# A change to a kernel

A Trainium2 kernel in Tile for eight cores. Each change is traced through the code before it is run; then its result is given, and at the end why.

## The inputs

From the reference program:

~~~python
D_MODEL = 1024
BATCH = 1
SEQ = 512
DEPTH = 1
CHUNK = 64
EPS = 1e-6
LRU_WIDTH = D_MODEL
LRU_HEADS = 8
LRU_HEAD_DIM = LRU_WIDTH // LRU_HEADS
LRU_CONV = 4
LRU_C = 8.0
CONV_WIDTH = D_MODEL
CONV_GROUPS = 8
CONV_K = 3
N_BRANCHES = 2
IN_COLS = 2 * LRU_WIDTH + 3 * CONV_WIDTH + N_BRANCHES * D_MODEL
PEER_HEADS = 8
PEER_NKEYS = 128
PEER_N = PEER_NKEYS * PEER_NKEYS
PEER_DKEY = 256
PEER_HALF = PEER_DKEY // 2
PEER_TOPK = 16
PEER_BLOCK = 128
kernel_name = "hybrid_rglru_shortconv_peer"
_drawn_inputs = setup_float32
def setup_float32(seed: int = 0) -> dict:
    key = jax.random.key(0)
    ks = jax.random.split(key, 20)
    f = jnp.float32
    L = DEPTH
    def nrm(k, shape, scale):
        return jax.random.normal(k, shape, f) * scale
    x = nrm(ks[0], (BATCH, SEQ, D_MODEL), 1.0)
    norm1_g = 1.0 + nrm(ks[1], (L, D_MODEL), 0.02)
    w_in = nrm(ks[2], (L, D_MODEL, IN_COLS), D_MODEL ** -0.5)
    conv_a_w = nrm(ks[3], (L, LRU_CONV, LRU_WIDTH), LRU_CONV ** -0.5)
    conv_a_b = nrm(ks[4], (L, LRU_WIDTH), 0.01)
    w_a = nrm(ks[5], (L, LRU_HEADS, LRU_HEAD_DIM, LRU_HEAD_DIM), LRU_HEAD_DIM ** -0.5)
    b_a = nrm(ks[6], (L, LRU_WIDTH), 0.01)
    w_x = nrm(ks[7], (L, LRU_HEADS, LRU_HEAD_DIM, LRU_HEAD_DIM), LRU_HEAD_DIM ** -0.5)
    b_x = nrm(ks[8], (L, LRU_WIDTH), 0.01)
    a_init = jax.random.uniform(ks[9], (L, LRU_WIDTH), f, 0.9, 0.999)
    sig = a_init ** (1.0 / LRU_C)
    lru_lambda = jnp.log(sig) - jnp.log1p(-sig)
    conv_b_w = nrm(ks[10], (L, CONV_K, CONV_WIDTH), CONV_K ** -0.5)
    w_out = nrm(ks[11], (L, D_MODEL, D_MODEL), D_MODEL ** -0.5)
    norm2_g = 1.0 + nrm(ks[12], (L, D_MODEL), 0.02)
    peer_wq = nrm(ks[13], (L, D_MODEL, PEER_HEADS * PEER_DKEY), D_MODEL ** -0.5)
    peer_subkeys = nrm(ks[14], (L, PEER_HEADS, 2, PEER_NKEYS, PEER_HALF), PEER_HALF ** -0.5)
    peer_u = nrm(ks[15], (L, PEER_N, D_MODEL), D_MODEL ** -0.5)
    peer_v = nrm(ks[16], (L, PEER_N, D_MODEL), PEER_HEADS ** -0.5)
    final_g = 1.0 + nrm(ks[17], (D_MODEL,), 0.02)
    return {"x": x, "norm1_g": norm1_g, "w_in": w_in, "conv_a_w": conv_a_w, "conv_a_b": conv_a_b,
            "w_a": w_a, "b_a": b_a, "w_x": w_x, "b_x": b_x, "lru_lambda": lru_lambda,
            "conv_b_w": conv_b_w, "w_out": w_out, "norm2_g": norm2_g, "peer_wq": peer_wq,
            "peer_subkeys": peer_subkeys, "peer_u": peer_u, "peer_v": peer_v, "final_g": final_g}
def setup_float32(seed=0):
    import zlib
    import numpy as np
    out = dict(_drawn_inputs(seed))
    spreads = {}
    factors = {'b_a': 51.297, 'b_x': 38.198, 'final_g': 8.238}
    for name, (base, spread) in spreads.items():
        noise = np.random.default_rng([zlib.crc32(name.encode()), seed]).standard_normal(out[name].shape)
        drawn = base * np.exp(spread * noise) if base else spread * noise
        out[name] = __import__('jax').numpy.asarray(drawn.astype(out[name].dtype))
    for name, factor in factors.items():
        out[name] = (out[name] * factor).astype(out[name].dtype)
    return out
def setup_inputs():
    return {k: jnp.asarray(v).astype(jnp.bfloat16) for k, v in setup_float32(0).items()}
~~~

## The kernel

This version passes the check below.

~~~python
from concourse import mybir
import concourse.bass as bass
from concourse.masks import make_identity
BF = mybir.dt.bfloat16
F32 = mybir.dt.float32
U32 = mybir.dt.uint32
A = mybir.AluOpType
AF = mybir.ActivationFunctionType
AX = mybir.AxisListType
GROUPS = [list(range(8))]
EPS = 1e-6
def input_shard_spec():
    a = ("core_a", "core_b", "hbm")
    return {
        "conv_a_w": (None, None, a),
        "conv_a_b": (None, a),
        "w_a": (None, a, None, None),
        "b_a": (None, a),
        "w_x": (None, a, None, None),
        "b_x": (None, a),
        "lru_lambda": (None, a),
        "conv_b_w": (None, None, a),
        "peer_wq": (None, None, a),
        "peer_subkeys": (None, a, None, None, None),
        "peer_u": (None, a, None),
        "peer_v": (None, a, None),
    }
def kernel(tc, ins, outs):
    nc = tc.nc
    pid = nc.sync.partition_id()
    out = outs[0][0]
    E = mybir.EngineType
    with tc.sbuf_pool(name="sb", bufs=1) as sb, tc.psum_pool(name="ps", bufs=1) as ps:
        mgr = [sb.tile([128, 8, 32], BF, name=f"mgr{h}") for h in range(2)]
        xall = [sb.tile([128, 8, 8, 32], BF, name=f"xall{h}") for h in range(2)]
        pk = [sb.tile([128, 96], BF, name=f"pk{h}") for h in range(2)]
        gt = [sb.tile([128, 8, 256], BF, name=f"gt{m}") for m in range(4)]
        orx = [sb.tile([128, 1024], BF, name=f"orx{m}") for m in range(4)]
        fin = [sb.tile([128, 1024], BF, name=f"fin{m}") for m in range(4)]
        shared = [t[:] for t in mgr + xall + pk + gt + orx + fin]
        with tc.collective(replica_groups=GROUPS, shared_outs=shared, sems=18) as cc:
            sems = list(cc.sems)
            def send(dst, src, **how):
                sem = sems.pop(0)
                inc = cc.remote_dma_broadcast_einops(dst, src, remote_sem=sem, **how)
                cc.wait_inc(sem, inc, acquire=[dst])
            K = dict(tc=tc, nc=nc, ins=ins, out=out, sb=sb, ps=ps, pid=pid, send=send, mgr=mgr,
                     xall=xall, pk=pk, gt=gt, orx=orx, fin=fin)
            with tc.manual_schedule(engines={E.PE, E.DVE, E.Activation, E.SP, E.Pool}):
                with tc.sbuf_pool(name="arena", bufs=1) as arena:
                    body(arena=arena, **K)
def rstd(nc, sb, nhalf, ms, p, name):
    r = sb.tile([128, 1], F32, name=name)
    nc.gpsimd.tensor_tensor(out=r[0:p], in0=ms, in1=nhalf[0:p, 0:1], op=A.pow)
    return r
class At:
    def __init__(self, arena, offset):
        self.arena, self.offset = arena, offset
    def tile(self, shape, dtype, name, bufs=1):
        n = {BF: 2, F32: 4, U32: 4}[dtype]
        for s in shape[1:]:
            n *= s
        n = (n + 31) // 32 * 32
        if not hasattr(self, "seen"):
            self.seen = {}
        if name not in self.seen:
            self.seen[name] = self.offset
            self.offset += n * bufs
        return self.arena.tile(shape, dtype, name=name, bufs=bufs, offset=self.seen[name])
def body(*, tc, nc, ins, out, sb, arena, ps, pid, send, mgr, xall, pk, gt, orx, fin):
    V, S, T, P = nc.vector, nc.scalar, nc.tensor, nc.gpsimd
    ld = nc.sync.dma_start
    a_x, a_w, a_v, ea = At(arena, 0), At(arena, 16384), At(arena, 30720), At(arena, 63488)
    def mm_tile(name="mm", bufs=4):
        return ps.tile([128, 512], F32, name=name, bufs=bufs)
    def tp_tile():
        return ps.tile([128, 8, 128], BF, name="tp", bufs=2)
    lam = ea.tile([1, 128], BF, name="lam")
    nc.scalar.dma_start(out=lam[:], in_=ins["lru_lambda"][:, :])
    g1r = ea.tile([1, 1024], BF, name="g1r")
    nc.scalar.dma_start(out=g1r[:], in_=ins["norm1_g"][0:1, :])
    x = a_x.tile([128, 4, 1024], BF, name="x")
    xsrc = ins["x"][0].rearrange("(m p) d -> m p d", p=128)
    win = a_w.tile([128, 8, 7, 128], BF, name="win")
    wsrc = ins["w_in"][0].rearrange("(k p) (s c) -> s p k c", p=128, s=7)
    def ld_x(m):
        ld(out=x[:, m], in_=xsrc[m])
    def ld_w(s):
        ld(out=win[:, :, s], in_=wsrc[s][:, :, bass.ds(pid * 128, 128)])
    ld_x(0)
    ld_x(1)
    ld_w(0)
    ld_w(1)
    wa = ea.tile([128, 2, 128], BF, name="wa")
    ld(out=wa[:, 0], in_=ins["w_a"][0, 0])
    ld(out=wa[:, 1], in_=ins["w_x"][0, 0])
    ld_w(4)
    ld_x(2)
    ld_w(2)
    ld_x(3)
    for s in (3, 5, 6):
        ld_w(s)
    wout = a_v.tile([128, 8, 1024], BF, name="wout")
    wo_src = ins["w_out"][0].rearrange("(k p) d -> p k d", p=128)
    for q in range(4):
        ld(out=wout[:, 2 * q : 2 * q + 2], in_=wo_src[:, 2 * q : 2 * q + 2])
    xo = ea.tile([64, 1024], BF, name="xo")
    for m in range(4):
        ld(out=xo[m * 16 : m * 16 + 16], in_=ins["x"][0][bass.ds(pid * 16 + m * 128, 16), :])
    usrc = ins["peer_u"][0].rearrange("(e j) d -> j e d", j=128)
    ur = {}
    wq = sb.tile([128, 8, 256], BF, name="wq")
    def ld_u(e):
        ur[e] = a_v.tile([128, 2, 1024], BF, name="ur", bufs=4)
        ld(out=ur[e][:], in_=usrc[:, 2 * e : 2 * e + 2])
    ld_u(0)
    ld_u(1)
    ld(out=wq[:], in_=ins["peer_wq"][0].rearrange("(k p) c -> p k c", p=128))
    sk = ea.tile([128, 2, 128], BF, name="sk")
    ld(out=sk[:], in_=ins["peer_subkeys"][0, 0].rearrange("h n k -> n h k"))
    ld_u(2)
    ld_u(3)
    rows = ea.tile([18, 128], BF, name="rows")
    ident = sb.tile([128, 128], BF, name="ident")
    make_identity(nc, ident[:])
    nhalf = sb.tile([128, 1], F32, name="nhalf")
    P.memset(nhalf[:], -0.5)
    P.dma_start(out=rows[0:4], in_=ins["conv_a_w"][0])
    P.dma_start(out=rows[4:5], in_=ins["conv_a_b"][:, :])
    P.dma_start(out=rows[5:6], in_=ins["b_a"][:, :])
    P.dma_start(out=rows[6:7], in_=ins["b_x"][:, :])
    P.dma_start(out=rows[7:10], in_=ins["conv_b_w"][0])
    P.dma_start(out=rows[10:18], in_=ins["norm2_g"][0].rearrange("(k p) -> k p", p=128))
    onesb = sb.tile([128, 128], BF, name="onesb")
    V.memset(onesb[:], 1.0)
    onesf = sb.tile([32, 128], F32, name="onesf")
    V.memset(onesf[:], 1.0)
    xap = ea.tile([128, 515], BF, name="xap")
    V.memset(xap[:, 0:3], 0.0)
    cvp = ea.tile([128, 514], BF, name="cvp")
    V.memset(cvp[:, 0:2], 0.0)
    lt = mm_tile()
    T.matmul(lt[:, 0:1], lhsT=lam[:], rhs=onesb[0:1, 0:1], start=True, stop=True)
    sp = ea.tile([128, 1], F32, name="sp")
    S.activation(sp[:], lt[:, 0:1], AF.Softplus, scale=-1.0)
    c4 = ea.tile([128, 1], F32, name="c4")
    V.tensor_scalar(out=c4[:], in0=sp[:], scalar1=-4.0, scalar2=None, op0=A.mult)
    g1 = ea.tile([128, 1024], BF, name="g1")
    for d in range(2):
        gp = mm_tile()
        T.matmul(gp[:], lhsT=onesb[0:1, :], rhs=g1r[:, d * 512 : d * 512 + 512], start=True,
                 stop=True)
        V.tensor_copy(g1[:, d * 512 : d * 512 + 512], gp[:])
    wt = mm_tile("va", 2)
    for _ in range(24):
        T.matmul(wt[:, 0:128], lhsT=onesb[:], rhs=onesb[:], start=True, stop=True)
    warm = ea.tile([128, 1], F32, name="warm")
    S.activation(warm[:], sp[:], AF.Exp, scale=-1.0)
    ss = ea.tile([128, 4], F32, name="ss")
    mse = ea.tile([128, 4], F32, name="mse")
    xT = a_x.tile([128, 8, 512], BF, name="xT")
    junk = ea.tile([128, 1024], BF, name="junk")
    xn, r1 = {}, {}
    def squares(m):
        S.activation(junk[:], x[:, m], AF.Square, accum_out=ss[:, m : m + 1])
        P.tensor_scalar(out=mse[:, m : m + 1], in0=ss[:, m : m + 1], scalar1=1.0 / 1024,
                        scalar2=EPS, op0=A.mult, op1=A.add)
        r1[m] = rstd(nc, ea, nhalf, mse[:, m : m + 1], 128, f"r1{m}")
    def scale(m):
        xn[m] = ea.tile([128, 1024], BF, name="xn", bufs=2)
        for d in (0, 512):
            V.scalar_tensor_tensor(out=xn[m][:, d : d + 512], in0=x[:, m, d : d + 512],
                                   scalar=r1[m][:], in1=g1[:, d : d + 512], op0=A.mult,
                                   op1=A.mult)
    def flip(m, eng):
        for d in (0, 4):
            tp = tp_tile()
            for k in range(4):
                T.transpose(tp[:, k], xn[m][:, (d + k) * 128 : (d + k) * 128 + 128], ident[:])
            dst = xT[:, d : d + 4, m * 128 : m * 128 + 128]
            (V.tensor_copy if eng is V else S.copy)(dst, tp[:, 0:4])
    def proj(s, h, acc):
        for k in range(8):
            T.matmul(acc, lhsT=win[:, k, s], rhs=xT[:, k, h * 256 : h * 256 + 256], start=k == 0,
                     stop=k == 7)
    def f32t(name):
        return ea.tile([128, 256], F32, name=name, bufs=1)
    def bft(name):
        return ea.tile([128, 256], BF, name=name, bufs=1)
    vec = sb.tile([128, 18], F32, name="vec")
    hb = ea.tile([128, 2], F32, name="hb")
    dg = ea.tile([128, 7, 128], BF, name="dg")
    def vectors():
        vt = tp_tile()
        T.transpose(vt[:, 0, 0:18], rows[:], ident[0:18, 0:18])
        V.tensor_copy(vec[:], vt[:, 0, 0:18])
        for q, col in enumerate((0, 1, 2, 3, 7, 8, 9)):
            V.tensor_scalar(out=dg[:, q], in0=ident[:], scalar1=vec[:, col : col + 1],
                            scalar2=None, op0=A.mult)
        V.tensor_scalar(out=hb[:], in0=vec[:, 5:7], scalar1=0.5, scalar2=None, op0=A.mult)
    hh = ea.tile([128, 512], F32, name="hh")
    W = [dict() for _ in range(2)]
    def lru_conv(h):
        w, c = W[h], h * 256
        acc = mm_tile()
        for q in range(4):
            T.matmul(acc[:, 0:256], lhsT=dg[:, q], rhs=xap[:, c + q : c + q + 256], start=q == 0,
                     stop=q == 3)
        w["xc"] = bft(f"xc{h}")
        S.activation(w["xc"][:], acc[:, 0:256], AF.Identity, bias=vec[:, 4:5])
    def lru_gates(h):
        w = W[h]
        acc = mm_tile()
        for q in range(2):
            T.matmul(acc[:, q * 256 : q * 256 + 256], lhsT=wa[:, q], rhs=w["xc"][:], start=True,
                     stop=True)
        w["tr"], w["ti"] = f32t(f"tr{h}"), f32t(f"ti{h}")
        S.activation(w["tr"][:], acc[:, 0:256], AF.Tanh, scale=0.5, bias=hb[:, 0:1])
        w["tl"], w["al"] = f32t(f"tl{h}"), f32t(f"al{h}")
        S.activation(w["tl"][:], w["tr"][:], AF.Tanh, scale=c4[:], bias=c4[:])
        S.activation(w["al"][:], w["tr"][:], AF.Exp, scale=c4[:], bias=c4[:])
        S.activation(w["ti"][:], acc[:, 256:512], AF.Tanh, scale=0.5, bias=hb[:, 1:2])
        w["a2"] = f32t(f"a2{h}")
        V.tensor_tensor(out=w["a2"][:], in0=w["al"][:], in1=w["al"][:], op=A.mult)
        V.scalar_tensor_tensor(out=w["a2"][:], in0=w["a2"][:], scalar=1.0, in1=w["tl"][:],
                               op0=A.add, op1=A.mult)
        w["ix"] = f32t(f"ix{h}")
        V.scalar_tensor_tensor(out=w["ix"][:], in0=w["ti"][:], scalar=1.0, in1=w["xc"][:],
                               op0=A.add, op1=A.mult)
    def lru_root(h):
        w = W[h]
        w["sq"] = f32t(f"sq{h}")
        S.activation(w["sq"][:], w["a2"][:], AF.Sqrt, scale=-1.0)
    def lru_scan(h):
        w, c = W[h], h * 256
        V.scalar_tensor_tensor(out=w["ix"][:], in0=w["sq"][:], scalar=0.25, in1=w["ix"][:],
                               op0=A.mult, op1=A.mult)
        V.tensor_tensor_scan(hh[:, c : c + 256], w["al"][:], w["ix"][:],
                             0.0 if h == 0 else hh[:, c - 1 : c], A.mult, A.add)
    pga = ps.tile([128, 512], F32, name="va", bufs=2)
    def gate_in(h):
        w, c = W[h], h * 256
        proj(1, h, pga[:, c : c + 256])
    def gate_poly(h):
        w, c = W[h], h * 256
        w["g3"], w["th"], w["ga"] = f32t(f"g3{h}"), f32t(f"th{h}"), f32t(f"ga{h}")
        V.tensor_copy(w["ga"][:], pga[:, c : c + 256])
        V.tensor_tensor(out=w["g3"][:], in0=w["ga"][:], in1=w["ga"][:], op=A.mult)
        V.tensor_scalar(out=w["g3"][:], in0=w["g3"][:], scalar1=0.044715, scalar2=1.0, op0=A.mult,
                        op1=A.add)
        V.tensor_tensor(out=w["g3"][:], in0=w["g3"][:], in1=w["ga"][:], op=A.mult)
        S.activation(w["th"][:], w["g3"][:], AF.Tanh, scale=0.7978845608028654)
    def gate_out(h):
        w = W[h]
        V.scalar_tensor_tensor(out=w["g3"][:], in0=w["th"][:], scalar=1.0, in1=w["ga"][:],
                               op0=A.add, op1=A.mult)
    def xa_in(h):
        acc = mm_tile()
        proj(0, h, acc[:, 0:256])
        S.copy(xap[:, 3 + h * 256 : 259 + h * 256], acc[:, 0:256])
    def cv_in(h):
        w, c = W[h], h * 256
        acc = mm_tile()
        proj(4, h, acc[:, 0:256])
        w["cb"] = bft(f"cb{h}")
        S.copy(w["cb"][:], acc[:, 0:256])
        acc = mm_tile()
        proj(2, h, acc[:, 0:256])
        V.tensor_tensor(out=cvp[:, 2 + c : 258 + c], in0=acc[:, 0:256], in1=w["cb"][:], op=A.mult)
    def cv_conv(h):
        w, c = W[h], h * 256
        w["py"] = mm_tile("va", 2) if h == 0 else mm_tile()
        for q in range(3):
            T.matmul(w["py"][:, 0:256], lhsT=dg[:, 4 + q], rhs=cvp[:, c + q : c + q + 256],
                     start=q == 0, stop=q == 2)
    def cv_out(h):
        w = W[h]
        acc = mm_tile()
        proj(3, h, acc[:, 0:256])
        w["bb"] = bft(f"bb{h}")
        S.copy(w["bb"][:], acc[:, 0:256])
        w["yb"] = f32t(f"yb{h}")
    def cv_mul(h):
        w = W[h]
        V.tensor_tensor(out=w["yb"][:], in0=w["py"][:, 0:256], in1=w["bb"][:], op=A.mult)
    def sig(h, s):
        w = W[h]
        acc = mm_tile()
        proj(s, h, acc[:, 0:256])
        w[s] = f32t(f"sg{s}{h}")
        S.activation(w[s][:], acc[:, 0:256], AF.Tanh, scale=0.5)
    def merge_a(h):
        w = W[h]
        V.scalar_tensor_tensor(out=w["g3"][:], in0=w[5][:], scalar=1.0, in1=w["g3"][:], op0=A.add,
                               op1=A.mult)
    def merge(h):
        w, c = W[h], h * 256
        V.scalar_tensor_tensor(out=w["yb"][:], in0=w[6][:], scalar=1.0, in1=w["yb"][:], op0=A.add,
                               op1=A.mult)
        V.tensor_tensor(out=w["g3"][:], in0=w["g3"][:], in1=hh[:, c : c + 256], op=A.mult)
        mg = ea.tile([128, 8, 32], BF, name="mg", bufs=2)
        V.tensor_tensor(out=mg[:].rearrange("p s (m i) -> p m s i", m=2),
                        in0=w["g3"][:].rearrange("p (m s i) -> p m s i", m=2, s=8),
                        in1=w["yb"][:].rearrange("p (m s i) -> p m s i", m=2, s=8), op=A.add)
        send(mgr[h][:], mg[:], rearrange="R p S f -> S p R f")
    uT = sb.tile([128, 8, 16, 128], BF, name="uT")
    def uflip(e, eng):
        tp = tp_tile()
        for k in range(8):
            T.transpose(tp[:, k], ur[e // 2][:, e % 2, k * 128 : k * 128 + 128], ident[:])
        (V.tensor_copy if eng is V else S.copy)(uT[:, :, e], tp[:])
    skT = sb.tile([128, 2, 128], BF, name="skT")
    def kflip():
        tp = tp_tile()
        for hf in range(2):
            T.transpose(tp[:, hf], sk[:, hf], ident[:])
        V.tensor_copy(skT[:], tp[:, 0:2])
    xoT = ea.tile([128, 8, 64], BF, name="xoT")
    def oflip():
        tp = tp_tile()
        for k in range(8):
            T.transpose(tp[:, k, 0:64], xo[:, k * 128 : k * 128 + 128], ident[0:64, 0:64])
        V.tensor_copy(xoT[:], tp[:, :, 0:64])
    hhi = [sb.tile([128, 8, 32], BF, name=f"hhi{h}") for h in range(2)]
    hlo = [sb.tile([128, 8, 32], BF, name=f"hlo{h}") for h in range(2)]
    g2b = vec[:, 10:18].unsqueeze(2).broadcast_to([128, 8, 32])
    def wo_mm(h):
        w = W[h]
        acc = mm_tile()
        w["wo"] = acc[:, 0:256].rearrange("p (k t) -> p k t", t=32)
        for k in range(8):
            for r in range(8):
                T.matmul(w["wo"][:, k], lhsT=wout[:, r, k * 128 : k * 128 + 128],
                         rhs=mgr[h][:, r], start=r == 0, stop=r == 7)
    a_n = At(arena, 0)
    def norm2(h):
        w = W[h]
        hT = a_n.tile([128, 8, 32], F32, name=f"hT{h}")
        V.scalar_tensor_tensor(out=hT[:], in0=w["wo"], scalar=0.5,
                               in1=xoT[:, :, h * 32 : h * 32 + 32], op0=A.mult, op1=A.add)
        hsq = a_n.tile([128, 8, 32], BF, name=f"hsq{h}")
        V.tensor_tensor(out=hsq[:], in0=hT[:], in1=hT[:], op=A.mult)
        w["hT"], w["hsq"] = hT, hsq
    def norm2_sum(h):
        w = W[h]
        hT, hsq = w["hT"], w["hsq"]
        sm = mm_tile()
        for k in range(8):
            T.matmul(sm[0:32, 0:1], lhsT=hsq[:, k], rhs=onesb[:, 0:1], start=k == 0, stop=k == 7)
        hg = a_n.tile([128, 8, 32], F32, name=f"hg{h}")
        ms2 = a_n.tile([32, 1], F32, name=f"ms2{h}")
        V.tensor_scalar(out=ms2[:], in0=sm[0:32, 0:1], scalar1=1.0 / 1024, scalar2=EPS,
                        op0=A.mult, op1=A.add)
        r2 = rstd(nc, ea, nhalf, ms2[:], 32, f"r2{h}")
        V.tensor_tensor(out=hg[:], in0=hT[:], in1=g2b, op=A.mult)
        dr = a_n.tile([32, 32], F32, name=f"dr{h}")
        V.tensor_scalar(out=dr[:], in0=ident[0:32, 0:32], scalar1=r2[0:32], scalar2=None,
                        op0=A.mult)
        w["hg"], w["dr"] = hg, dr
    def norm2_out(h):
        w = W[h]
        hT, hg, dr = w["hT"], w["hg"], w["dr"]
        bc = mm_tile()
        T.matmul(bc[:, 0:32], lhsT=onesf[:], rhs=dr[:], start=True, stop=True)
        xs = a_n.tile([128, 8, 32], BF, name=f"xs{h}")
        V.tensor_tensor(out=xs[:], in0=hg[:],
                        in1=bc[:, 0:32].unsqueeze(1).broadcast_to([128, 8, 32]), op=A.mult)
        send(xall[h][:].rearrange("p r k f -> p r (k f)"), xs[:].rearrange("p k f -> p (k f)"),
             repeat="R p f -> S p R f")
        V.tensor_copy(hhi[h][:], hT[:])
        V.tensor_tensor(out=hlo[h][:], in0=hT[:], in1=hhi[h][:], op=A.subtract)
    qT = [sb.tile([128, 2, 2, 128], BF, name=f"qT{h}") for h in range(2)]
    def query(h):
        acc = mm_tile()
        for hf in range(2):
            o = acc[:, hf * 256 : hf * 256 + 256]
            for k in range(8):
                T.matmul(o, lhsT=wq[:, k, hf * 128 : hf * 128 + 128], rhs=xall[h][:, :, k, :],
                         start=k == 0, stop=k == 7)
            S.copy(qT[h][:, hf].rearrange("p m (r i) -> p m r i", i=16),
                   o.rearrange("p (r m i) -> p m r i", r=8, m=2))
    def scores(h):
        sc = mm_tile()[:].rearrange("p (m f n) -> p m f n", m=2, f=2)
        for m in range(2):
            for hf in range(2):
                T.matmul(sc[:, m, hf], lhsT=qT[h][:, hf, m], rhs=skT[:, hf], start=True, stop=True)
        return sc
    a_k = At(arena, 16384)
    def topk(h, sc):
        top = sb.tile([128, 2, 2, 16], F32, name="top", bufs=2)
        idx = sb.tile([128, 2, 2, 16], U32, name="idx", bufs=2)
        for m in range(2):
            for hf in range(2):
                s, t, x = sc[:, m, hf], top[:, m, hf], idx[:, m, hf]
                rest = a_k.tile([128, 128], F32, name="rest", bufs=2)
                V.max(t[:, 0:8], s)
                V.match_replace(rest[:], t[:, 0:8], s, -3.0e38)
                V.max_index(x[:, 0:8], t[:, 0:8], s)
                V.max(t[:, 8:16], rest[:])
                V.max_index(x[:, 8:16], t[:, 8:16], rest[:])
        idf = sb.tile([128, 2, 2, 16], F32, name="idf", bufs=1)
        V.tensor_scalar(out=idf[:, :, 0], in0=idx[:, :, 0], scalar1=128.0, scalar2=None, op0=A.mult)
        V.tensor_copy(idf[:, :, 1], idx[:, :, 1])
        cand = sb.tile([128, 2, 64], F32, name="cand", bufs=1)
        code = sb.tile([128, 2, 64], F32, name="code", bufs=1)
        for dst, src in ((cand, top), (code, idf)):
            for lo, a0, na, nb in ((0, 0, 1, 16), (16, 1, 3, 8), (40, 4, 4, 4), (56, 8, 8, 1)):
                sh = [128, 2, na, nb]
                V.tensor_tensor(
                    out=dst[:, :, lo : lo + na * nb].rearrange("p m (a b) -> p m a b", b=nb),
                    in0=src[:, :, 0, a0 : a0 + na].unsqueeze(3).broadcast_to(sh),
                    in1=src[:, :, 1, 0:nb].unsqueeze(2).broadcast_to(sh), op=A.add)
        best = sb.tile([128, 2, 16], F32, name="best", bufs=1)
        pos = sb.tile([128, 2, 16], U32, name="pos", bufs=1)
        for m in range(2):
            rest2 = sb.tile([128, 64], F32, name="rest2", bufs=2)
            V.max(best[:, m, 0:8], cand[:, m])
            V.match_replace(rest2[:], best[:, m, 0:8], cand[:, m], -3.0e38)
            V.max_index(pos[:, m, 0:8], best[:, m, 0:8], cand[:, m])
            V.max(best[:, m, 8:16], rest2[:])
            V.max_index(pos[:, m, 8:16], best[:, m, 8:16], rest2[:])
        sh = [128, 2, 16]
        dl = sb.tile(sh, F32, name="dl", bufs=1)
        V.tensor_tensor(out=dl[:], in0=best[:], in1=best[:, :, 0:1].broadcast_to(sh),
                        op=A.subtract)
        th = sb.tile(sh, F32, name="th", bufs=1)
        return dict(dl=dl, th=th, pos=pos, code=code)
    def topk_exp(w):
        S.activation(w["th"][:], w["dl"][:], AF.Tanh, scale=0.5)
    def topk_codes(w):
        sh, pos, code, th = [128, 2, 16], w["pos"], w["code"], w["th"]
        posb = sb.tile(sh, BF, name="posb", bufs=1)
        V.tensor_copy(posb[:], pos[:])
        eq = a_k.tile([128, 2, 64, 16], BF, name="eq")
        prd = a_k.tile([128, 2, 64, 16], F32, name="prd")
        pc = sb.tile(sh, F32, name="pc", bufs=1)
        for m in range(2):
            V.tensor_tensor(out=eq[:, m], in0=iot[:, 0:64],
                            in1=posb[:, m].unsqueeze(1).broadcast_to([128, 64, 16]),
                            op=A.is_equal)
        V.tensor_tensor(out=prd[:], in0=eq[:],
                        in1=code[:].unsqueeze(3).broadcast_to([128, 2, 64, 16]), op=A.mult)
        V.tensor_reduce(out=pc[:], in_=prd[:].rearrange("p m c k -> p m k c"), axis=AX.X, op=A.add)
        pci = sb.tile([128, 2, 2, 16], U32, name="pci", bufs=1)
        ijg = sb.tile([128, 2, 3, 16], BF, name="ijg", bufs=2)
        V.tensor_copy(pci[:, 0], pc[:])
        V.tensor_scalar(out=pci[:, 1], in0=pci[:, 0], scalar1=127, scalar2=None,
                        op0=A.bitwise_and)
        V.tensor_scalar(out=pci[:, 0], in0=pci[:, 0], scalar1=7, scalar2=None,
                        op0=A.logical_shift_right)
        V.tensor_copy(ijg[:, :, 0:2].rearrange("p m c k -> p c m k"), pci[:])
        den = sb.tile(sh, F32, name="den", bufs=1)
        V.tensor_scalar(out=den[:], in0=th[:], scalar1=-1.0, scalar2=1.0, op0=A.mult, op1=A.add)
        rden = sb.tile(sh, F32, name="rden", bufs=1)
        V.reciprocal(rden[:], den[:])
        ex = sb.tile(sh, F32, name="ex", bufs=1)
        V.scalar_tensor_tensor(out=ex[:], in0=th[:], scalar=1.0, in1=rden[:], op0=A.add,
                               op1=A.mult)
        zz = sb.tile([128, 2], F32, name="zz", bufs=1)
        V.tensor_reduce(out=zz[:], in_=ex[:], axis=AX.X, op=A.add)
        rz = sb.tile([128, 2], F32, name="rz", bufs=1)
        V.reciprocal(rz[:], zz[:])
        V.tensor_tensor(out=ijg[:, :, 2], in0=ex[:], in1=rz[:].unsqueeze(2).broadcast_to(sh),
                        op=A.mult)
        return ijg
    def picks(h, ijg):
        tq = tp_tile()
        for m in range(2):
            for c in range(3):
                T.transpose(tq[0:16, m * 3 + c], ijg[:, m, c], ident[:])
        psd = sb.tile([16, 8, 6, 16], BF, name="psd", bufs=2)
        S.copy(psd[:].rearrange("p s c i -> p c s i"),
               tq[0:16, 0:6].rearrange("p c (s i) -> p c s i", i=16))
        send(pk[h][:], psd[:].rearrange("p s c i -> p s (c i)"),
             rearrange="R k S f -> S (R k) f")
    la = At(arena, 63488)
    onehot = {}
    def gates(m):
        ijg = pk[m // 2][:].rearrange("p (m c i) -> p m c i", m=2, c=3)[:, m % 2]
        bc = lambda c: ijg[:, c].unsqueeze(1).broadcast_to([128, 128, 16])
        oa = la.tile([128, 128, 16], BF, name="oa", bufs=2)
        ob = la.tile([128, 128, 16], BF, name="ob", bufs=2)
        V.tensor_tensor(out=ob[:], in0=iot[:], in1=bc(1), op=A.is_equal)
        V.tensor_tensor(out=oa[:], in0=iot[:], in1=bc(0), op=A.is_equal)
        V.tensor_tensor(out=oa[:], in0=oa[:], in1=bc(2), op=A.mult)
        onehot[m] = oa, ob
    def gmat(m):
        oa, ob = onehot[m]
        gs = la.tile([128, 8, 16, 16], BF, name="gs", bufs=2)
        for q in range(4):
            gp = mm_tile()[:].rearrange("p (t i) -> p t i", t=4)
            for t in range(4):
                T.matmul(gp[:, t], lhsT=ob[:, :, 4 * q + t], rhs=oa[:, :, 4 * q + t],
                         start=True, stop=True)
            S.copy(gs[:, :, :, 4 * q : 4 * q + 4].rearrange("p s i t -> p t (s i)"), gp)
        send(gt[m][:], gs[:].rearrange("p s i t -> p s (i t)"), rearrange="R p S f -> S p R f")
    act = At(arena, 0).tile([128, 2, 16, 256], BF, name="act")
    def ublock(h, e):
        acc = mm_tile()
        for q in range(2):
            for k in range(8):
                T.matmul(acc[:, q * 256 : q * 256 + 256], lhsT=uT[:, k, e + q],
                         rhs=xall[h][:, :, k, :], start=k == 0, stop=k == 7)
        S.activation(act[:, h, e : e + 2].rearrange("p e t -> p (e t)"), acc[:],
                     AF.Gelu_apprx_tanh)
    hps = {}
    def gated(m):
        hp = la.tile([128, 16, 128], BF, name="hp", bufs=2)
        V.tensor_tensor(
            out=hp[:].rearrange("p e (r i) -> p e r i", i=16),
            in0=act[:, m // 2].rearrange("p e (r m i) -> p e r m i", r=8, m=2)[:, :, :, m % 2],
            in1=gt[m][:].rearrange("p r (e i) -> p e r i", i=16), op=A.mult)
        hps[m] = hp
    def vblock(m):
        hp = hps[m]
        os = la.tile([128, 1024], BF, name="os", bufs=2)
        acc = [mm_tile("va", 2) for _ in range(2)]
        for e in range(16):
            for d in range(2):
                T.matmul(acc[d][:], lhsT=hp[:, e], rhs=v[:, e, d * 512 : d * 512 + 512],
                         start=e == 0, stop=e == 15)
        S.copy(os[:, 0:512], acc[0][:])
        V.tensor_copy(os[:, 512:1024], acc[1][:])
        send(orx[m][:], os[:], rearrange="R (S i) f -> S (R i) f")
    ys = {}
    a_y = At(arena, 16384)
    def resid(m):
        ys[m] = [mm_tile() for _ in range(2)]
        c = m % 2 * 16
        for k in range(8):
            o = ys[m][k // 4][0:16, k % 4 * 128 : k % 4 * 128 + 128]
            T.matmul(o, lhsT=hhi[m // 2][:, k, c : c + 16], rhs=ident[:], start=k % 4 == 0,
                     stop=False, skip_group_check=True)
            T.matmul(o, lhsT=hlo[m // 2][:, k, c : c + 16], rhs=ident[:], start=False,
                     stop=False, skip_group_check=True)
    def finish(m):
        y = ys[m]
        for d in range(2):
            T.matmul(y[d][0:16], lhsT=sel[:], rhs=orx[m][:, d * 512 : d * 512 + 512], start=False,
                     stop=True, skip_group_check=True)
        yo = a_y.tile([16, 1024], BF, name="yo", bufs=2)
        yg = a_y.tile([16, 1024], F32, name="yg", bufs=2)
        s3 = la.tile([16, 3], F32, name="s3", bufs=2)
        S.activation(yo[:, 0:512], y[0][0:16], AF.Square, scale=1.0 / 32, accum_out=s3[:, 0:1])
        yj = a_y.tile([16, 512], BF, name="yj", bufs=2)
        V.tensor_tensor(out=yg[:, 512:1024], in0=y[1][0:16], in1=gf[:, 512:1024], op=A.mult)
        S.activation(yj[:], y[1][0:16], AF.Square, scale=1.0 / 32, accum_out=s3[:, 1:2])
        V.tensor_tensor(out=yg[:, 0:512], in0=y[0][0:16], in1=gf[:, 0:512], op=A.mult)
        V.tensor_scalar(out=s3[:, 2:3], in0=s3[:, 0:1], scalar1=s3[:, 1:2], scalar2=EPS,
                        op0=A.add, op1=A.add)
        r3 = rstd(nc, la, nhalf, s3[:, 2:3], 16, f"r3{m}")
        S.activation(yo[:, 0:512], yg[:, 0:512], AF.Copy, scale=r3[0:16])
        V.tensor_scalar(out=yo[:, 512:1024], in0=yg[:, 512:1024], scalar1=r3[0:16], scalar2=None,
                        op0=A.mult)
        send(fin[m][:], yo[:], repeat="R i f -> S (R i) f")
        ld(out=out[m * 128 : m * 128 + 128, :], in_=fin[m][:])
    squares(0)
    squares(1)
    scale(0)
    flip(0, S)
    scale(1)
    flip(1, S)
    vectors()
    xa_in(0)
    gate_in(0)
    squares(2)
    lru_conv(0)
    scale(2)
    cv_in(0)
    lru_gates(0)
    gate_poly(0)
    squares(3)
    lru_root(0)
    lru_scan(0)
    flip(2, S)
    scale(3)
    cv_out(0)
    cv_conv(0)
    cv_mul(0)
    gate_out(0)
    sig(0, 5)
    merge_a(0)
    flip(3, V)
    sig(0, 6)
    merge(0)
    iot = sb.tile([128, 128, 16], BF, name="iot")
    P.iota(iot[:], [[1, 128], [0, 16]], base=0, channel_multiplier=0,
           allow_small_or_imprecise_dtypes=True)
    sel = sb.tile([128, 16], BF, name="sel")
    with nc.allow_low_precision(reason="0/1 sums are exact"):
        V.tensor_reduce(out=sel[:], in_=ident[:].rearrange("p (r i) -> p i r", i=16),
                        axis=AX.X, op=A.add)
    xa_in(1)
    gate_in(1)
    lru_conv(1)
    cv_in(1)
    lru_gates(1)
    gate_poly(1)
    cv_conv(1)
    oflip()
    wo_mm(0)
    norm2(0)
    lru_root(1)
    cv_out(1)
    norm2_sum(0)
    cv_mul(1)
    lru_scan(1)
    sig(1, 5)
    norm2_out(0)
    gate_out(1)
    merge_a(1)
    sig(1, 6)
    merge(1)
    kflip()
    for e in range(4):
        uflip(e, S if e % 2 else V)
    query(0)
    wo_mm(1)
    norm2(1)
    sc0 = scores(0)
    norm2_sum(1)
    uflip(4, S)
    uflip(5, S)
    norm2_out(1)
    ld_u(4)
    ld_u(5)
    w0 = topk(0, sc0)
    for p in range(8):
        if p < 2:
            ld_u(6 + p)
        ublock(0, 2 * p)
        for e in (2 * p + 6, 2 * p + 7):
            if e < 16:
                uflip(e, S)
        if p == 3:
            topk_exp(w0)
            ijg0 = topk_codes(w0)
        if p == 4:
            query(1)
            sc1 = scores(1)
        if p == 6:
            picks(0, ijg0)
    seen = sb.tile([1, 8], BF, name="seen")
    ld(out=seen[:], in_=xall[1][0:1, 0, 0, 0:8])
    v = At(arena, 30720).tile([128, 16, 1024], BF, name="v")
    vsrc = ins["peer_v"][0].rearrange("(e j) d -> j e d", j=128)
    for e in range(8):
        ld(out=v[:, 2 * e : 2 * e + 2], in_=vsrc[:, 2 * e : 2 * e + 2])
    gf = la.tile([16, 1024], BF, name="gf")
    ld(out=gf[:], in_=ins["final_g"][:].rearrange("(o d) -> o d", o=1).broadcast_to([16, 1024]))
    w1 = topk(1, sc1)
    ublock(1, 0)
    topk_exp(w1)
    ijg1 = topk_codes(w1)
    gates(0)
    gates(1)
    for p in range(1, 8):
        ublock(1, 2 * p)
        if p == 2:
            picks(1, ijg1)
        if p == 5:
            gmat(0)
        if p == 6:
            gmat(1)
    gates(2)
    gated(0)
    gmat(2)
    gates(3)
    vblock(0)
    gated(1)
    gmat(3)
    vblock(1)
    gated(2)
    resid(0)
    finish(0)
    vblock(2)
    gated(3)
    resid(1)
    finish(1)
    vblock(3)
    resid(2)
    finish(2)
    resid(3)
    finish(3)
~~~

## The check

Each version is built for the chip and then run in the instruction-level simulator with its race detector on. The run must end, and the outputs must be finite and agree with the reference within bounds. A version can fail by a data race, a semaphore race, a deadlock, NaN or inf, wrong values, a read of memory that it has not written, or a refusal by the build. The simulator fills memory that was never written with NaN and refuses most reads of bytes that still belong to an earlier tile. Tile gives a tile its slot at its first write; tiles of one tag take their slots in the order in which the code first writes them, while other ready work may be reordered; a deadlock over slots is found when the kernel is built.

## Change 1, to the kernel above

~~~diff
--- before.py
+++ after.py
@@ -100,26 +100,23 @@
     ld_x(3)
     for s in (3, 5, 6):
         ld_w(s)
+    xo = ea.tile([64, 1024], BF, name="xo")
+    for m in range(4):
+        ld(out=xo[m * 16 : m * 16 + 16], in_=ins["x"][0][bass.ds(pid * 16 + m * 128, 16), :])
     wout = a_v.tile([128, 8, 1024], BF, name="wout")
     wo_src = ins["w_out"][0].rearrange("(k p) d -> p k d", p=128)
     for q in range(4):
         ld(out=wout[:, 2 * q : 2 * q + 2], in_=wo_src[:, 2 * q : 2 * q + 2])
-    xo = ea.tile([64, 1024], BF, name="xo")
-    for m in range(4):
-        ld(out=xo[m * 16 : m * 16 + 16], in_=ins["x"][0][bass.ds(pid * 16 + m * 128, 16), :])
     usrc = ins["peer_u"][0].rearrange("(e j) d -> j e d", j=128)
     ur = {}
-    wq = sb.tile([128, 8, 256], BF, name="wq")
     def ld_u(e):
         ur[e] = a_v.tile([128, 2, 1024], BF, name="ur", bufs=4)
         ld(out=ur[e][:], in_=usrc[:, 2 * e : 2 * e + 2])
-    ld_u(0)
-    ld_u(1)
-    ld(out=wq[:], in_=ins["peer_wq"][0].rearrange("(k p) c -> p k c", p=128))
+    wq = sb.tile([128, 8, 256], BF, name="wq")
     sk = ea.tile([128, 2, 128], BF, name="sk")
-    ld(out=sk[:], in_=ins["peer_subkeys"][0, 0].rearrange("h n k -> n h k"))
-    ld_u(2)
-    ld_u(3)
+    seen = sb.tile([1, 8], BF, name="seen")
+    def hold(ap):
+        ld(out=seen[:], in_=ap)
     rows = ea.tile([18, 128], BF, name="rows")
     ident = sb.tile([128, 128], BF, name="ident")
     make_identity(nc, ident[:])
@@ -249,6 +246,8 @@
         V.tensor_scalar(out=w["g3"][:], in0=w["g3"][:], scalar1=0.044715, scalar2=1.0, op0=A.mult,
                         op1=A.add)
         V.tensor_tensor(out=w["g3"][:], in0=w["g3"][:], in1=w["ga"][:], op=A.mult)
+    def gate_tanh(h):
+        w = W[h]
         S.activation(w["th"][:], w["g3"][:], AF.Tanh, scale=0.7978845608028654)
     def gate_out(h):
         w = W[h]
@@ -303,6 +302,7 @@
                         in0=w["g3"][:].rearrange("p (m s i) -> p m s i", m=2, s=8),
                         in1=w["yb"][:].rearrange("p (m s i) -> p m s i", m=2, s=8), op=A.add)
         send(mgr[h][:], mg[:], rearrange="R p S f -> S p R f")
+        hold(mg[0:1, 0, 0:8])
     uT = sb.tile([128, 8, 16, 128], BF, name="uT")
     def uflip(e, eng):
         tp = tp_tile()
@@ -321,8 +321,7 @@
         for k in range(8):
             T.transpose(tp[:, k, 0:64], xo[:, k * 128 : k * 128 + 128], ident[0:64, 0:64])
         V.tensor_copy(xoT[:], tp[:, :, 0:64])
-    hhi = [sb.tile([128, 8, 32], BF, name=f"hhi{h}") for h in range(2)]
-    hlo = [sb.tile([128, 8, 32], BF, name=f"hlo{h}") for h in range(2)]
+    hh2 = [sb.tile([128, 8, 32], BF, name=f"hh2{h}") for h in range(2)]
     g2b = vec[:, 10:18].unsqueeze(2).broadcast_to([128, 8, 32])
     def wo_mm(h):
         w = W[h]
@@ -340,23 +339,23 @@
                                in1=xoT[:, :, h * 32 : h * 32 + 32], op0=A.mult, op1=A.add)
         hsq = a_n.tile([128, 8, 32], BF, name=f"hsq{h}")
         V.tensor_tensor(out=hsq[:], in0=hT[:], in1=hT[:], op=A.mult)
-        w["hT"], w["hsq"] = hT, hsq
+        hg = a_n.tile([128, 8, 32], F32, name=f"hg{h}")
+        V.tensor_tensor(out=hg[:], in0=hT[:], in1=g2b, op=A.mult)
+        w["hT"], w["hsq"], w["hg"] = hT, hsq, hg
     def norm2_sum(h):
         w = W[h]
         hT, hsq = w["hT"], w["hsq"]
         sm = mm_tile()
         for k in range(8):
             T.matmul(sm[0:32, 0:1], lhsT=hsq[:, k], rhs=onesb[:, 0:1], start=k == 0, stop=k == 7)
-        hg = a_n.tile([128, 8, 32], F32, name=f"hg{h}")
         ms2 = a_n.tile([32, 1], F32, name=f"ms2{h}")
         V.tensor_scalar(out=ms2[:], in0=sm[0:32, 0:1], scalar1=1.0 / 1024, scalar2=EPS,
                         op0=A.mult, op1=A.add)
         r2 = rstd(nc, ea, nhalf, ms2[:], 32, f"r2{h}")
-        V.tensor_tensor(out=hg[:], in0=hT[:], in1=g2b, op=A.mult)
         dr = a_n.tile([32, 32], F32, name=f"dr{h}")
         V.tensor_scalar(out=dr[:], in0=ident[0:32, 0:32], scalar1=r2[0:32], scalar2=None,
                         op0=A.mult)
-        w["hg"], w["dr"] = hg, dr
+        w["dr"] = dr
     def norm2_out(h):
         w = W[h]
         hT, hg, dr = w["hT"], w["hg"], w["dr"]
@@ -367,8 +366,8 @@
                         in1=bc[:, 0:32].unsqueeze(1).broadcast_to([128, 8, 32]), op=A.mult)
         send(xall[h][:].rearrange("p r k f -> p r (k f)"), xs[:].rearrange("p k f -> p (k f)"),
              repeat="R p f -> S p R f")
-        V.tensor_copy(hhi[h][:], hT[:])
-        V.tensor_tensor(out=hlo[h][:], in0=hT[:], in1=hhi[h][:], op=A.subtract)
+        hold(xs[0:1, 0, 0:8])
+        V.tensor_copy(hh2[h][:], hT[:])
     qT = [sb.tile([128, 2, 2, 128], BF, name=f"qT{h}") for h in range(2)]
     def query(h):
         acc = mm_tile()
@@ -529,9 +528,7 @@
         c = m % 2 * 16
         for k in range(8):
             o = ys[m][k // 4][0:16, k % 4 * 128 : k % 4 * 128 + 128]
-            T.matmul(o, lhsT=hhi[m // 2][:, k, c : c + 16], rhs=ident[:], start=k % 4 == 0,
-                     stop=False, skip_group_check=True)
-            T.matmul(o, lhsT=hlo[m // 2][:, k, c : c + 16], rhs=ident[:], start=False,
+            T.matmul(o, lhsT=hh2[m // 2][:, k, c : c + 16], rhs=ident[:], start=k % 4 == 0,
                      stop=False, skip_group_check=True)
     def finish(m):
         y = ys[m]
@@ -564,60 +561,71 @@
     xa_in(0)
     gate_in(0)
     squares(2)
+    gate_poly(0)
     lru_conv(0)
     scale(2)
     cv_in(0)
+    squares(3)
+    scale(3)
     lru_gates(0)
-    gate_poly(0)
-    squares(3)
+    iot = sb.tile([128, 128, 16], BF, name="iot")
+    P.iota(iot[:], [[1, 128], [0, 16]], base=0, channel_multiplier=0,
+           allow_small_or_imprecise_dtypes=True)
+    flip(2, V)
+    gate_tanh(0)
     lru_root(0)
     lru_scan(0)
-    flip(2, S)
-    scale(3)
     cv_out(0)
     cv_conv(0)
     cv_mul(0)
     gate_out(0)
     sig(0, 5)
     merge_a(0)
+    sig(0, 6)
     flip(3, V)
-    sig(0, 6)
     merge(0)
-    iot = sb.tile([128, 128, 16], BF, name="iot")
-    P.iota(iot[:], [[1, 128], [0, 16]], base=0, channel_multiplier=0,
-           allow_small_or_imprecise_dtypes=True)
+    ld_u(0)
+    ld_u(1)
+    ld(out=wq[:], in_=ins["peer_wq"][0].rearrange("(k p) c -> p k c", p=128))
+    ld(out=sk[:], in_=ins["peer_subkeys"][0, 0].rearrange("h n k -> n h k"))
+    oflip()
+    xa_in(1)
+    gate_in(1)
+    gate_poly(1)
+    lru_conv(1)
+    cv_in(1)
+    lru_gates(1)
+    gate_tanh(1)
+    lru_root(1)
+    wo_mm(0)
+    norm2(0)
+    cv_conv(1)
+    cv_out(1)
+    norm2_sum(0)
+    lru_scan(1)
+    cv_mul(1)
+    sig(1, 5)
+    norm2_out(0)
+    ld_u(2)
+    gate_out(1)
+    merge_a(1)
+    sig(1, 6)
+    merge(1)
+    ld_u(3)
     sel = sb.tile([128, 16], BF, name="sel")
     with nc.allow_low_precision(reason="0/1 sums are exact"):
         V.tensor_reduce(out=sel[:], in_=ident[:].rearrange("p (r i) -> p i r", i=16),
                         axis=AX.X, op=A.add)
-    xa_in(1)
-    gate_in(1)
-    lru_conv(1)
-    cv_in(1)
-    lru_gates(1)
-    gate_poly(1)
-    cv_conv(1)
-    oflip()
-    wo_mm(0)
-    norm2(0)
-    lru_root(1)
-    cv_out(1)
-    norm2_sum(0)
-    cv_mul(1)
-    lru_scan(1)
-    sig(1, 5)
-    norm2_out(0)
-    gate_out(1)
-    merge_a(1)
-    sig(1, 6)
-    merge(1)
+    uflip(0, S)
+    uflip(1, V)
     kflip()
-    for e in range(4):
-        uflip(e, S if e % 2 else V)
+    uflip(2, S)
+    uflip(3, V)
     query(0)
     wo_mm(1)
     norm2(1)
     sc0 = scores(0)
+    ublock(0, 0)
     norm2_sum(1)
     uflip(4, S)
     uflip(5, S)
@@ -628,20 +636,19 @@
     for p in range(8):
         if p < 2:
             ld_u(6 + p)
-        ublock(0, 2 * p)
+        if p:
+            ublock(0, 2 * p)
         for e in (2 * p + 6, 2 * p + 7):
             if e < 16:
                 uflip(e, S)
-        if p == 3:
+        if p == 4:
             topk_exp(w0)
             ijg0 = topk_codes(w0)
-        if p == 4:
             query(1)
             sc1 = scores(1)
         if p == 6:
             picks(0, ijg0)
-    seen = sb.tile([1, 8], BF, name="seen")
-    ld(out=seen[:], in_=xall[1][0:1, 0, 0, 0:8])
+    hold(xall[1][0:1, 0, 0, 0:8])
     v = At(arena, 30720).tile([128, 16, 1024], BF, name="v")
     vsrc = ins["peer_v"][0].rearrange("(e j) d -> j e d", j=128)
     for e in range(8):
~~~

### Trace

1. Hunks in order.
 - Loads: `xo` moves ahead of `wout`. The four `ld_u`, the `wq` load and the `sk` load leave the prologue. `seen` (16 bytes per partition) is created early, and `hold(ap)` is an SP DMA into it.
 - `gate_poly` is split; the Tanh becomes `gate_tanh`.
 - `merge` gains `hold(mg[...])`, and `norm2_out` gains `hold(xs[...])`.
 - `hhi`/`hlo` (four tiles of 512 B) become `hh2` (two).
 - `hg` moves from `norm2_sum` to `norm2`.
 - `resid` loses the `hlo` matmul.
 - Schedule: `gate_poly`, `scale(3)`, `iot`, `flip(2)`, `oflip`, `wo_mm(0)`, the `ld_u` calls and `sel` move; `ublock(0, 0)` goes before `norm2_sum(1)`; `topk_exp`/`topk_codes` go to p == 4.

2. Does each moved SP load still precede its reader, and can SP block itself? SP order is: x, win and wa loads, `xo`, `wout`, hold(mg of h = 0), `ld_u(0)`, `ld_u(1)`, `wq`, `sk`, hold(xs0), `ld_u(2)`, hold(mg of h = 1), `ld_u(3)`, hold(xs1), `ld_u(4)`, and so on.
 - `merge(0)` needs win, wa, x and the Pool-loaded `rows`, all issued before its hold.
 - xs0 needs `mgr[0]`, `wout` and `xo`, all earlier.
 - xs1 needs nothing after its hold.
 - `ld_u(4)` takes the `ur` slot of `ur[0]`, freed by `uflip(0)` and `uflip(1)`. `ld_u(6)` takes that of `ur[2]`, freed by `uflip(4)` and `uflip(5)`.
 No cycle passes through SP.

3. Do the holds race? `ld(out=seen[:], in_=ap)` repeats a write of one tile. The Trainium skill says that one queue does not order two DMAs, so the order must come from a completion wait. `seen` is an ordinary pool tile, so Tile tracks write after write and generates that wait. The reads of `mg` and `xs` are accesses that delay their release, and both are written just before.

4. First half, h = 0. `gate_poly(0)` copies `pga[:, 0:256]` after `gate_in(0)`. It writes `ga` and `g3`; `gate_tanh(0)` then reads `g3` and writes `th`, and `gate_out(0)` reads `th` and `ga` later, so every name has a writer. `gate_in(1)` writes the other half of the same bank, and its start flag clears bits over the bank, not data. Half 0 is already complete, and Tile serializes the two engines on that bank.

 `xn` has 2 slots. `scale(2)` reuses that of `xn[0]`, flipped in `flip(0)`; `scale(3)` that of `xn[1]`, flipped in `flip(1)`. Both stay live until `flip(2, V)` and `flip(3, V)`. VectorE reaches `flip(2, V)` after the `lru_gates(0)` vector work, which waits only on ScalarE work issued earlier. `xa_in(1)` follows both flips, so xT columns 256:512 are written.

5. "va" slots: `wt`, `pga`, then `py` of h = 0. `wt` has no later reader, so `py` takes its bank while `pga` stays live to `gate_poly(1)`. That fits in 2.

6. "mm" slots (4) in the second half, in first-write order: lru_gates acc A1, wo0 A2, py1 A3, cv_out A4, sm A5, sig5 A6, bc A7, sig6 A8. A5 needs A1, read by the two gate Tanh activations already issued. A6 needs A2, read by `norm2(0)`, which precedes `norm2_sum(0)` on VectorE. A7 needs A3, read by `cv_mul(1)`, before `norm2_out(0)` on VectorE; its `bb` copy follows `lru_root(1)` on ScalarE without waiting for A7. A8 needs A4, read by that copy. Clear.

7. `norm2` now allocates `hg`. Per half, `a_n` holds hT 1024 + hsq 512 + hg 1024 + ms2 128 at most + dr 128 + xs 512 = 3328 B; two halves take 6656, below 8192, so only `x` is overlaid. The last read of `x` is `scale(3)`, long before `norm2(0)`. The operands are fp32 SBUF and the broadcast `vec`, legal for VectorE.

8. The moved `ublock(0, 0)`: is `act` still laid over dead bytes? `act` is `At(arena, 0)`, 2·16·256·2 = 16384 B, over all `a_n` tiles. In the new text order its first write, the ScalarE Gelu, comes after `norm2(1)` writes hT1, hsq1 and hg1, and before `norm2_sum(1)` and `norm2_out(1)` read them and write ms21, dr1 and xs1. So the slot cannot be given at the Gelu's place in the text; it must wait until `V.tensor_copy(hh2[h][:], hT[:])` of h = 1 and the xs1 send and hold are done. Does that wait close into a cycle?

9. With the Gelu stalled, ScalarE also holds back `uflip(4, S)` and `uflip(5, S)`.
 - PE continues: ublock matmuls, sm, the transposes of uflips 4 and 5, bc.
 - "tp" has 2 slots, freed by `uflip(2, S)` (before the Gelu) and `uflip(3, V)`; both transposes fit, and the next use of "tp" comes after bc.
 - "mm": query acc, wo1, sc0, ublock acc are four. sm takes query's slot (its copies precede the Gelu); bc takes wo1's, read by `norm2(1)`. sc0 stays until `topk(0)`.
 - VectorE: ms2, dr, hg·bc, hh2. The pow is on the Pool engine.
 None of these printed consumers is a ScalarE instruction after the Gelu, so the releases can arrive.

10. Could `act` take its slot before hT1 instead, which would be a deadlock? The Gelu needs the ublock matmuls, behind `wo_mm(1)` and `scores(0)` on PE. VectorE is free for `norm2(1)` as soon as wo1 exists, since its earlier entries hang on earlier PE work. hT1 comes first by sixteen 256-column matmuls plus `scores(0)`. xs1, dr1 and ms21 are first written while hT1 is live, so they precede `act` too. One point is not shown: whether slots under `manual_schedule` are granted per engine or in full text order. Per-engine order admits this schedule.

11. Later loop. `ublock(0, 2)` needs uT 2 and 3, flipped before; p = 3 needs 6 and 7, flipped at p = 0; p = 7 needs 14 and 15, flipped at p = 4. The block count is 1 + 7 = 8, and `if p:` skips only the block already done. `topk_codes(w0)` at p = 4 precedes `picks(0)` at p = 6 and `topk(1)`, so `code`, `dl` and `th` with one slot are read before rewrite. `iot` is written by Pool long before.

12. `resid` without `hlo`: the first matmul at k = 0 and k = 4 has start, clearing the bank; k = 1..3 write columns whose bits are clear, hence overwrite; `finish` adds. Dropping `hlo` rounds the residual to bf16, about 2^-9 relative, of the order of the bf16 output's own rounding. `sel` is written before `finish`.

13. Weighing: no unwritten read and no unordered access was found. The riskiest place is `act` over hT1, hg1 and xs1; the `hh2` copy and the xs1 release close it, with nothing before them waiting on the stalled Gelu. What remains is a slot deadlock if slots were granted in strict text order, and less so the residual's rounding. The forecast is a pass, with that reserve.

Verdict before the run: it passes the check (chance of passing: 63 in 100).

### Result

The version deadlocked.

~~~text
concourse.bass_interp.DeadlockException: Deadlock detected!
Tile act_239 (needed by I-845, InstActivation from kernel.py::503) is waiting for a slot of tag 'offset=0 bytes=16384 bufs=1 align_bytes=32' of pool 'arena' (bufs=1); live tiles on the bytes of that tag's free slots: hT1_817, hg1_821.
If tiles on the same bytes must be live at the same time, give one of them other bytes, for example with offset= or a larger ring window.
Core 0, ins I-856, InstTensorScalarPtr from kernel.py::352 deadlocked waiting for instruction I-845, InstActivation from kernel.py::503 to start in instruction I-856
Core 0, ins I-858, InstTensorTensor from kernel.py::54 deadlocked waiting for instruction I-856, InstTensorScalarPtr from kernel.py::352 to complete in instruction I-858
Core 0, ins I-860, InstTensorScalarPtr from kernel.py::356 deadlocked waiting for instruction I-858, InstTensorTensor from kernel.py::54 to complete in instruction I-860
Core 0, ins I-860, InstTensorScalarPtr from kernel.py::356 deadlocked waiting for instruction I-845, InstActivation from kernel.py::503 to start in instruction I-860
Core 0, ins I-860, InstTensorScalarPtr from kernel.py::356 deadlocked waiting for instruction I-856, InstTensorScalarPtr from kernel.py::352 to start in instruction I-860
Core 0, ins I-870, InstTensorCopy from kernel.py::311 deadlocked waiting for instruction I-845, InstActivation from kernel.py::503 to start in instruction I-870
Core 0, ins I-880, InstTensorCopy from kernel.py::311 deadlocked waiting for instruction I-870, InstTensorCopy from kernel.py::311 to start in instruction I-880
Core 0, ins I-882, InstMatmult from kernel.py::363 deadlocked waiting for instruction I-860, InstTensorScalarPtr from kernel.py::356 to complete in instruction I-882
Core 0, ins I-884, InstTensorTensor from kernel.py::365 deadlocked waiting for instruction I-882, InstMatmult from kernel.py::363 to complete in instruction I-884
Core 0, ins I-884, InstTensorTensor from kernel.py::365 
~~~

## Trying a fix

The message says that `act` (I-845, the Gelu of `ublock(0, 0)`) needs 16384 bytes at offset 0, where hT1_817 and hg1_821 are live. Tile keeps the first writes of overlapping placed tiles in program order. The change puts this Gelu before `norm2_sum(1)`, so ms21 (I-856) and dr1 (I-860) wait for it. I-858, likely the pow, waits for I-856; I-860 waits for I-858; matmul I-882, likely `bc`, waits for I-860; I-884 waits for I-882 and likely reads hg1. That read and the later `hh2` copy of hT1 never come, so `act` never starts. Step 10 wrongly let ms21, dr1 and xs1 precede `act`. The printed message is cut at I-884. A repair must put every first write and last read of these tiles before the Gelu. Moving one call past `norm2_out(1)` does that and still leaves it ahead of `topk(0)`.

~~~diff
--- before.py
+++ after.py
@@ -626,9 +626,9 @@
     norm2(1)
     sc0 = scores(0)
-    ublock(0, 0)
     norm2_sum(1)
     uflip(4, S)
     uflip(5, S)
     norm2_out(1)
+    ublock(0, 0)
     ld_u(4)
     ld_u(5)
~~~

`norm2_out(1)` now writes xs1 and issues its send, hold and `hh2` copy before the Gelu, so every tile under `act` can be released. The "mm" order becomes query, wo1, sc0, sm, bc, ublock: bc reuses query's slot and ublock that of wo1, both read by then. `if p:` still skips only the block already done. What remains is a fault hidden so far, chiefly the residual rounded once to bf16, or a hold on SP. Chance of passing: 85 in 100.

The patched version passed the check.

The run confirms that the deadlock is gone and that no hidden fault fails the check; the patched version was not run on a chip. The patch cures the fault, but on PE and ScalarE it gives up the whole hoist of `ublock(0, 0)`: only loads and VectorE work lie between its new and old places. "A repair must put" is too strong: other bytes for the h = 1 norm tiles, which the message suggests, would also serve.

## Why change 1 failed

The rule is settled from the tools' source: of tiles placed by offset that overlap, Tile keeps the first writes in program order, each waiting for the last use of the tiles written earlier on its bytes. It holds across engines and tags. The unchanged kernel was protected because its first `ublock` came after `norm2_out(1)`, so no first write of a norm tile stood behind that of `act`.

On a chip. The build stops while the instructions are being ordered, so no program exists and nothing reaches a chip.

The trace in hindsight. Step 8 found the right overlay and asked the right question, but it was wrong to make the Gelu wait for the xs1 send and hold: in code order xs1 comes after `act`, and the message lists only hT1 and hg1 as in the way. Step 10 answered it wrongly: "xs1, dr1 and ms21 are first written while hT1 is live, so they precede `act` too." That hT1 is live only makes `act` wait; it gives the later tiles no precedence over it. Step 9 fails for the same reason. It looked for ScalarE consumers behind the Gelu and listed "VectorE: ms2, dr, hg·bc, hh2" without asking whether the slots of `ms2` and `dr` wait on `act`.

Step 10 did record that full text order was possible, and step 13 named the resulting deadlock, but both then relied on per-engine order, which nothing printed granted. Step 13's "with nothing before them waiting on the stalled Gelu" is false: the `ms2` and `dr` writes come before the `hh2` copy and the xs1 release, and both wait on the Gelu. Step 7's total of 6656 bytes bounds the space and cannot bear on this order. Step 13's lesser worry, the residual's rounding, did not fail the check: the patched version passed with `hlo` still gone.

To carry over. When a move puts the first write of an overlaying tile between the first writes of a group of tiles on the same bytes, check whether the group's earlier tiles can be freed without its later ones. If they cannot, slots granted in code order deadlock, even when the writers are on different engines.
